# A change to a kernel

A Trainium2 kernel in Tile for eight cores. Each change is traced through the code before it is run; then its result is given, and at the end why.

## The inputs

From the reference program:

~~~python
D_MODEL = 1024
BATCH = 1
SEQ = 256
DEPTH = 2
HEAD_DIM = 64
RWKV_HEADS = (D_MODEL // 2) // HEAD_DIM
FOX_HEADS = (D_MODEL // 2) // HEAD_DIM
RWKV_WIDTH = RWKV_HEADS * HEAD_DIM
FOX_WIDTH = FOX_HEADS * HEAD_DIM
MIX_WIDTH = RWKV_WIDTH + FOX_WIDTH
DECAY_LORA = int(max(32, round(1.8 * RWKV_WIDTH ** 0.5 / 32) * 32))
AAA_LORA = int(max(32, round(1.8 * RWKV_WIDTH ** 0.5 / 32) * 32))
GATE_LORA = int(max(32, round(0.6 * RWKV_WIDTH ** 0.8 / 32) * 32))
RWKV_COLS = 3 * RWKV_WIDTH + DECAY_LORA + AAA_LORA + GATE_LORA
FOX_COLS = 3 * FOX_WIDTH + FOX_HEADS
IN_COLS = RWKV_COLS + FOX_COLS
FOX_BLOCK = 128
CONV_WIDTH = 31
D_FF = 2816
N_EXPERTS = 8
TOP_K = 2
D_FF_EXPERT = 3584
LN_EPS = 1e-5
GN_EPS = 64e-5
DEEPNORM_ALPHA = (2.0 * DEPTH) ** 0.25
DEEPNORM_BETA = (8.0 * DEPTH) ** -0.25
N_EVEN = (DEPTH + 1) // 2
N_ODD = DEPTH // 2
kernel_name = "hybrid_rwkv7_fox_conformer_moe_deepnorm"
~~~

## The kernel

This version passes the check below.

~~~python
import math
import numpy as np
import concourse.bass as bass
from concourse import mybir
F32 = mybir.dt.float32
BF16 = mybir.dt.bfloat16
F32R = mybir.dt.float32r
U32 = mybir.dt.uint32
ACT = mybir.ActivationFunctionType
ALU = mybir.AluOpType
AX = mybir.AxisListType
ALPHA = 4.0 ** 0.25
LN_EPS = 1e-5
GN_EPS = 64e-5
KAPPA = -math.exp(-0.5)
NB = 7
FFB = 512
def input_shard_spec():
    ax = ("core_a", "core_b", "hbm")
    return {
        "rwkv_w0": (None, ax),
        "rwkv_w_up": (None, None, ax),
        "rwkv_a0": (None, ax),
        "rwkv_a_up": (None, None, ax),
        "rwkv_g_up": (None, None, ax),
        "rwkv_k_k": (None, ax, None),
        "rwkv_k_a": (None, ax, None),
        "rwkv_r_k": (None, ax, None),
        "rwkv_gn_g": (None, ax, None),
        "rwkv_gn_b": (None, ax, None),
        "fox_b_f": (None, ax),
        "ffn_w_gate": (None, None, ax),
        "ffn_w_up": (None, None, ax),
        "ffn_w_down": (None, ax, None),
        "conv_w_dw": (None, None, ax),
        "conv_b_dw": (None, ax),
        "moe_w_gate": (None, None, None, ax),
        "moe_w_up": (None, None, None, ax),
        "moe_w_down": (None, None, ax, None),
    }
def _tables():
    import ml_dtypes
    i = np.arange(128)
    s, t = i[:, None], i[None, :]
    up = (s < t)
    upi = (s <= t)
    def within(b):
        return (s // b) == (t // b)
    u16 = up & within(16)
    off = [up & within(2 * b) & ~within(b) for b in (16, 32, 64)]
    ident = np.eye(128)
    masks = [ident, up, upi]
    for m in [u16] + off:
        masks += [m, m.T]
    sel = np.zeros((128, 64))
    for r in range(8):
        for p in range(16):
            for h in range(2):
                sel[16 * r + p, 32 * h + 16 * h + p] = 1.0
    neg = np.where(t > s, -1e30, 0.0)
    ones_up = up.astype(np.float64)
    qe = np.zeros((128, 128))
    for j in range(4):
        qe[j, 32 * j:32 * j + 32] = 1.0
    ahi = (ident * ALPHA).astype(ml_dtypes.bfloat16).astype(np.float64)
    alo = (ident * ALPHA - ahi).astype(ml_dtypes.bfloat16).astype(np.float64)
    tb = np.concatenate([m.astype(np.float64) for m in masks] + [sel, neg, ones_up, np.ones((128, 128)), qe, ahi, alo], axis=1)
    quarter = np.where((s % 32) == (t % 32), 0.25, 0.0)
    tf = np.concatenate([ident, np.ones((128, 128)), quarter], axis=1).astype(np.float32)
    return tb, tf
def kernel(tc, ins, outs):
    import ml_dtypes
    nc = tc.nc
    out = outs[0]
    tb_np, tf_np = _tables()
    tb_d = nc.inline_tensor(tb_np.astype(ml_dtypes.bfloat16), name="tabb")
    tf_d = nc.inline_tensor(tf_np, name="tabf")
    NTB = tb_np.shape[1]
    NTF = tf_np.shape[1]
    pid_s = nc.sync.partition_id()
    pid_a = nc.scalar.partition_id()
    pid_g = nc.gpsimd.partition_id()
    I = {k: v for k, v in ins.items()}
    big_cm = tc.sbuf_pool(name="big", bufs=1)
    big = big_cm.__enter__()
    ps_cm = tc.psum_pool(name="ps", bufs=8)
    psp = ps_cm.__enter__()
    cnt = [0]
    def ps(dt=F32):
        cnt[0] += 1
        n = 512 if dt == F32 else 1024
        return psp.tile([128, n], dt, name="ps%d" % cnt[0], tag="ps")
    BLK = 8192
    class Region:
        def __init__(self, base, size):
            self.base, self.size, self.cur = base, size, 0
        def tile(self, shape, dt, name):
            nb = int(np.prod(shape[1:])) * (2 if dt == BF16 else 4)
            nb = (nb + 31) // 32 * 32
            assert self.cur + nb <= self.size, (name, self.cur, nb, self.size)
            t = big.tile(list(shape), dt, name=name, offset=self.base + self.cur)
            self.cur += nb
            return t
        def reset(self, at=0):
            self.cur = at
    MW = 18 * BLK
    misc = Region(MW, 206 * 1024 - MW)
    regE = Region(5 * BLK, 8 * BLK)
    regC = Region(13 * BLK, 5 * BLK)
    PT = misc.tile
    TB = PT([128, NTB], BF16, "TB")
    TF = PT([128, NTF], F32, "TF")
    o = 0
    mk = {}
    TBO = {}
    for nme in ("ident", "up", "upi", "u16", "u16L", "o16", "o16L", "o32", "o32L", "o64", "o64L"):
        mk[nme] = TB[:, o:o + 128]
        TBO[nme] = o
        o += 128
    sel = [TB[:, o:o + 32], TB[:, o + 32:o + 64]]
    o += 64
    mk["neg"] = TB[:, o:o + 128]
    mk["cup"] = TB[:, o + 128:o + 256]
    onesb = TB[:, o + 256:o + 384]
    aI = [TB[:, o + 512:o + 640], TB[:, o + 640:o + 768]]
    identb = mk["ident"]
    identf, onesf, quarter = TF[:, 0:128], TF[:, 128:256], TF[:, 256:384]
    X3 = PT([128, 8, 256], BF16, "X3")
    E5 = PT([128, 2, 20], BF16, "E5")
    regZ = Region(misc.base + misc.cur, 28 * 512)
    misc.cur += 28 * 512
    ZT = regZ.tile
    D2 = [None, None]
    D2[1] = PT([128, 2, 1024], BF16, "D2b")
    d1 = [ZT([32, 8, 128], BF16, "d1a"), PT([32, 8, 128], BF16, "d1b")]
    pp = PT([128, 2, 1024], BF16, "pp")
    yall = PT([128, 2, 128], BF16, "yall")
    x_own = ZT([32, 1024], BF16, "x_own")
    lnq = PT([128, 9, 256], BF16, "lnq")
    pcol = PT([128, 60], BF16, "pcol")
    pc = PT([128, 60], F32, "pc")
    zeros = PT([128, 2], F32, "zeros")
    zq = PT([128, 256], F32, "zq")
    zq2 = PT([128, 256], F32, "zq2")
    xq = PT([128, 256], BF16, "xq")
    own5 = PT([32, 20], BF16, "own5")
    sm = PT([128, 64], F32, "sm")
    wr = PT([128, 8, 8], BF16, "wr")
    wA = regE.tile([128, 8, 545], BF16, "wA")
    xs = regE.tile([128, 2, 1024], BF16, "xs")
    xT = regE.tile([128, 8, 256], BF16, "xT")
    w_out = regE.tile([128, 8, 1024], BF16, "w_out")
    fg = regE.tile([128, 8, 352], BF16, "fg")
    fu = regE.tile([128, 8, 352], BF16, "fu")
    fd = regE.tile([128, 3, 1024], BF16, "fd")
    x1T = regE.tile([128, 8, 8, 32], BF16, "x1T")
    D2[0] = misc.tile([128, 2, 1024], BF16, "D2a")
    RT = regC.tile
    w_up = RT([128, 64], BF16, "w_up")
    g_up = RT([96, 64], BF16, "g_up")
    gnb = RT([128, 2, 64], BF16, "gnb")
    x_d = I["x"]
    win = I["mix_w_in"]
    mu_d = I["rwkv_mu"]
    def col(c, p0, n, src, eng=None, w=1):
        (eng or nc.gpsimd).dma_start(out=pcol[p0:p0 + n, c:c + w], in_=src)
    def colv(src1d):
        return src1d.unsqueeze(1)
    def wseg(dst, src):
        return nc.sync.dma_start(out=wA[:, :, dst[0]:dst[1]], in_=src.rearrange("(c p) f -> p c f", p=128))
    mhalf = PT([128, 1], F32, "mhalf")
    nc.vector.memset(pcol[:], 0.0)
    nc.vector.memset(mhalf[:], -0.5)
    onesr = RT([64, 256], F32, "onesr")
    nc.vector.memset(onesr[:], 1.0)
    nc.scalar.dma_start(out=TB[:, 0:128], in_=tb_d[:, 0:128])
    for h in range(2):
        nc.sync.dma_start(out=xs[:, h, :], in_=x_d[0, h * 128:(h + 1) * 128, :])
    wseg((192, 256), win[0, :, 1536:1600])
    wseg((128, 192), win[0, :, bass.ds(pid_s * 64 + 1024, 64)])
    wseg((0, 64), win[0, :, bass.ds(pid_s * 64 + 512, 64)])
    r_w = wseg((64, 128), win[0, :, bass.ds(pid_s * 64, 64)])
    col(1, 64, 64, colv(mu_d[0, 1536:1600]))
    col(1, 0, 64, colv(mu_d[0, bass.ds(pid_g * 64 + 1024, 64)]))
    nc.gpsimd.dma_start(out=w_up[64:96, :], in_=I["rwkv_w_up"][0])
    nc.gpsimd.dma_start(out=w_up[96:128, :], in_=I["rwkv_a_up"][0])
    col(0, 0, 64, colv(mu_d[0, bass.ds(pid_g * 64 + 512, 64)]))
    col(0, 64, 64, colv(mu_d[0, bass.ds(pid_g * 64, 64)]))
    for c_, n_ in ((6, "rwkv_k_a"), (7, "rwkv_r_k")):
        col(c_, 0, 64, colv(I[n_][0, 0, :]))
    col(2, 0, 96, colv(mu_d[0, 1600:1696]))
    nc.gpsimd.dma_start(out=g_up[:], in_=I["rwkv_g_up"][0])
    with tc.issue_after(r_w.ins):
        col(3, 0, 64, colv(I["rwkv_w0"][0, :]), nc.scalar)
        col(4, 0, 64, colv(I["rwkv_a0"][0, :]), nc.scalar)
        col(26, 0, 1, colv(I["fox_b_f"][0, :]), nc.scalar)
        col(5, 0, 64, colv(I["rwkv_k_k"][0, 0, :]), nc.scalar)
        nc.scalar.dma_start(out=wA[:, :, 544:545], in_=win[0, :, bass.ds(pid_a + 3232, 1)].rearrange("(c p) f -> p c f", p=128))
    nc.sync.dma_start(out=TF[:], in_=tf_d[:, :])
    for q in range(2):
        wseg((352 + 64 * q, 416 + 64 * q), win[0, :, bass.ds(pid_s * 64 + 1696 + 512 * q, 64)])
    nc.sync.dma_start(out=TB[:, 128:NTB], in_=tb_d[:, 128:NTB])
    wseg((480, 544), win[0, :, bass.ds(pid_s * 64 + 1696 + 1024, 64)])
    wseg((256, 352), win[0, :, 1600:1696])
    nc.gpsimd.dma_start(out=gnb[:, 0, :], in_=I["rwkv_gn_g"][0, :, :].broadcast_to([128, 64]))
    nc.gpsimd.dma_start(out=gnb[:, 1, :], in_=I["rwkv_gn_b"][0, :, :].broadcast_to([128, 64]))
    iot8 = PT([128, 8], F32, "iot8")
    nc.gpsimd.iota(iot8[:], [[1, 8]], base=0, channel_multiplier=0, allow_small_or_imprecise_dtypes=True)
    iotab = PT([128, 256], BF16, "iotab")
    nc.gpsimd.iota(iotab[:], [[1, 256]], base=1, channel_multiplier=0, allow_small_or_imprecise_dtypes=True)
    iota5 = PT([128, 512], F32, "iota5")
    nc.gpsimd.iota(iota5[:], [[1, 512]], base=0, channel_multiplier=0, allow_small_or_imprecise_dtypes=True)
    wo = I["mix_w_out"]
    nc.sync.dma_start(out=w_out[0:64], in_=wo[0, 0:512, :].rearrange("(r p) f -> p r f", p=64))
    nc.sync.dma_start(out=w_out[64:128], in_=wo[0, 512:1024, :].rearrange("(r p) f -> p r f", p=64))
    for h in range(2):
        nc.sync.dma_start(out=x_own[16 * h:16 * h + 16, :], in_=x_d[0, bass.ds(pid_s * 16 + 128 * h, 16), :])
    nc.sync.dma_start(out=fg[:], in_=I["ffn_w_gate"][0].rearrange("(c p) f -> p c f", p=128))
    nc.sync.dma_start(out=fu[:], in_=I["ffn_w_up"][0].rearrange("(c p) f -> p c f", p=128))
    nc.sync.dma_start(out=fd[:, 0:2, :], in_=I["ffn_w_down"][0, 0:256, :].rearrange("(c p) f -> p c f", p=128))
    nc.sync.dma_start(out=fd[0:96, 2, :], in_=I["ffn_w_down"][0, 256:352, :])
    names = ["mix_ln_g", "mix_ln_b", "ffn_ln_g", "ffn_ln_b", "conv_b_pw2", "conv_post_ln_g", "conv_post_ln_b", "moe_ln_g", "moe_ln_b"]
    for n, nm in enumerate(names):
        nc.sync.dma_start(out=lnq[:, n, :], in_=I[nm][0].rearrange("(j f) -> j f", j=4).unsqueeze(1).broadcast_to([4, 32, 256]))
    col2 = PT([128, 60], BF16, "pcol2")
    pc2 = PT([128, 60], F32, "pc2")
    nc.vector.memset(col2[:], 0.0)
    nc.sync.dma_start(out=col2[:, 0:1], in_=colv(I["conv_b_pw1"][0, bass.ds(pid_s * 128, 128)]))
    nc.sync.dma_start(out=col2[:, 1:2], in_=colv(I["conv_b_pw1"][0, bass.ds(pid_s * 128 + 1024, 128)]))
    nc.sync.dma_start(out=col2[:, 2:10], in_=I["conv_ln_g"][0].rearrange("(c p) -> p c", p=128))
    nc.sync.dma_start(out=col2[:, 10:18], in_=I["conv_ln_b"][0].rearrange("(c p) -> p c", p=128))
    nc.sync.dma_start(out=col2[:, 18:49], in_=I["conv_w_dw"][0].rearrange("j c -> c j"))
    bdw = PT([1, 128], BF16, "bdw")
    nc.sync.dma_start(out=bdw[:], in_=I["conv_b_dw"][:, :])
    nc.sync.dma_start(out=wr[:], in_=I["moe_w_router"][0].rearrange("(c p) e -> p c e", p=128))
    def gate(d, g):
        if g is not None:
            tc.add_manual_dep(d.ins, g.ins.name, mybir.DependencyInfo(mybir.DependencyClass.Sync, mybir.DependencyReason.DATA), reason="pace")
    blk = {}
    NSL = 15
    def load_blk(i, g=None):
        e, k = i // 3, i % 3
        off = (i % NSL) * BLK
        if k < 2:
            if k == 0:
                t = big.tile([128, 8, 896], BF16, name="blk%d" % i, offset=off)
            else:
                t = blk[i - 1]
            src = I["moe_w_gate" if k == 0 else "moe_w_up"][0, e].rearrange("(c p) f -> p c f", p=128)
            gate(nc.sync.dma_start(out=t[:, :, 448 * k:448 * k + 448], in_=src), g)
        else:
            t = big.tile([128, 4, 1024], BF16, name="blk%d" % i, offset=off)
            wd_ = I["moe_w_down"][0, e]
            gate(nc.sync.dma_start(out=t[:, 0:3, :], in_=wd_[64:448, :].rearrange("(c p) f -> p c f", p=128)), g)
            gate(nc.sync.dma_start(out=t[:, 3, :], in_=wd_[0:128, :]), g)
        blk[i] = t
    load_blk(0)
    cc_cm = tc.collective(
        replica_groups=[list(range(8))],
        shared_outs=[d1[0][:], x1T[:], D2[0][:], d1[1][:], X3[:], D2[1][:]], sems=8)
    mm = nc.tensor.matmul
    tr = nc.tensor.transpose
    def transpose_x(src, dst, dve=False, q=False):
        for hc in range(2):
            for h in range(2):
                pt = ps(BF16)
                for c in range(4):
                    cc_ = hc * 4 + c
                    g_ = tr(pt[:, c * 128:(c + 1) * 128], tokcols(src, h, cc_) if q else src[:, h, cc_ * 128:(cc_ + 1) * 128], identb)
                o_ = dst[:, hc * 4:hc * 4 + 4, h * 128:(h + 1) * 128]
                i_ = pt[:, 0:512].rearrange("p (c t) -> p c t", c=4)
                if h == 0 or dve:
                    nc.vector.tensor_copy(o_, i_)
                else:
                    nc.scalar.copy(o_, i_)
        return g_
    identr = RT([128, 128], F32R, "identr")
    ones_r = RT([128, 64], F32R, "ones_r")
    def proj(c0, n, pout, po=0):
        for c in range(8):
            mm(pout[po:po + n, 0:256], wA[:, c, c0:c0 + n], xT[:, c, :], start=(c == 0), stop=(c == 7))
    dummy = RT([1, 1], F32, "dummy")
    omu = RT([128, 4], F32, "omu")
    hw = RT([128, 4], F32, "hw")
    kk2 = RT([64, 2], F32R, "kk2")
    cs = RT([64, 257], F32, "cs")
    zrow = ZT([1, 3, 256], F32, "zrow")
    vwa = RT([128, 256], F32, "vwa")
    kr = RT([128, 256], F32, "kr")
    wdad = RT([128, 256], BF16, "wdad")
    thw = RT([64, 256], F32, "thw")
    tha = RT([64, 256], F32, "tha")
    k0 = kr[0:64, :]
    sq = RT([64, 256], F32R, "sq")
    mb = RT([64, 6], F32, "mb")
    KH = KAPPA * 0.5
    Et = RT([64, 2, 129], F32, "Et")
    En = RT([64, 256], F32, "En")
    rn = RT([128, 2], F32, "rn")
    dg = RT([128, 2, 128], F32R, "dg")
    r0 = RT([64, 256], F32, "r0")
    kkn = RT([64, 256], F32, "kkn")
    uu = RT([64, 256], F32, "uu")
    k2 = RT([64, 256], F32, "k2")
    b2 = RT([64, 256], F32, "b2")
    KR = RT([64, 2, 2, 128], F32R, "KR")
    Bn = RT([64, 256], F32R, "Bn")
    Kk = RT([64, 256], F32R, "Kk")
    qk = ZT([64, 2, 256], BF16, "qk")
    V = nc.vector
    A_ = nc.scalar.activation
    def c2(ap):
        return ap.rearrange("p (c t) -> p c t", c=2)
    def pcc(a, b):
        V.tensor_copy(pc[:, a:b], pcol[:, a:b])
    def om(i):
        V.tensor_scalar(omu[:, i:i + 1], pc[:, i:i + 1], -1.0, 1.0, ALU.mult, ALU.add)
    def sh1(pg, n, ci, dst):
        return A_(dst[0:n, :], pg[0:n, 0:256], ACT.Identity, scale=omu[0:n, ci:ci + 1])
    def sh2(pg, n, ci, dst):
        return V.scalar_tensor_tensor(dst[0:n, 1:256], pg[0:n, 0:255], pc[0:n, ci:ci + 1], dst[0:n, 1:256], ALU.mult, ALU.add)
    def shift(pg, n, ci, dst):
        sh1(pg, n, ci, dst)
        return sh2(pg, n, ci, dst)
    early = tc.manual_schedule(engines={mybir.EngineType.PE, mybir.EngineType.DVE, mybir.EngineType.Activation, mybir.EngineType.Pool})
    early.__enter__()
    V.memset(cs[:, 0:1], 0.0)
    A_(dummy[:], mhalf[0:1, :], ACT.Exp)
    transpose_x(xs, xT, dve=True)
    pcc(1, 2)
    om(1)
    p2 = ps()
    proj(128, 128, p2)
    p1 = ps()
    proj(0, 128, p1)
    sh1(p2, 128, 1, vwa)
    pcc(3, 5)
    V.tensor_scalar(hw[0:64, 0:2], pc[0:64, 3:5], 0.5, None, ALU.mult)
    pcc(0, 1)
    om(0)
    sh2(p2, 128, 1, vwa)
    A_(wdad[64:96, :], vwa[64:96, :], ACT.Tanh)
    V.tensor_copy(wdad[96:128, :], vwa[96:128, :])
    pw = ps()
    mm(pw[0:64, 0:256], w_up[64:96, :], wdad[64:96, :], start=True, stop=True)
    pa = ps()
    mm(pa[0:64, 0:256], w_up[96:128, :], wdad[96:128, :], start=True, stop=True, tile_position=(96, 0))
    pcc(5, 6)
    V.tensor_tensor(kk2[:, 0:1], pc[0:64, 5:6], pc[0:64, 5:6], ALU.mult)
    V.tensor_tensor(kk2[:, 1:2], pc[0:64, 5:6], pc[0:64, 5:6], ALU.mult)
    pcc(26, 27)
    sh1(p1, 128, 0, kr)
    A_(thw[:], pw[0:64, 0:256], ACT.Tanh, scale=0.5, bias=hw[0:64, 0:1])
    A_(tha[:], pa[0:64, 0:256], ACT.Tanh, scale=0.5, bias=hw[0:64, 1:2])
    sh2(p1, 128, 0, kr)
    V.tensor_tensor(sq[:], k0, k0, ALU.mult)
    pss = ps()
    pF = ps()
    p4 = ps()
    for c in range(8):
        if c == 7:
            for i in range(2):
                mm(pss[:, 2 * i:2 * i + 2], sq[:, 128 * i:128 * i + 128], kk2[:], start=True, stop=True)
        mm(pF[0:1, 0:256], wA[:, c, 544:545], xT[:, c, :], start=(c == 0), stop=(c == 7))
    V.tensor_tensor_scan(cs[:, 1:257], onesr[:], thw[:], 0.0, ALU.add, ALU.add)
    V.tensor_scalar(rn[:], pss[:, 0:4:2], 1e-24, None, ALU.max)
    pow_i = nc.gpsimd.tensor_tensor(rn[:], rn[:], mhalf[:].broadcast_to([128, 2]), ALU.pow)
    mids = cs[:, 64:257:128]
    V.tensor_scalar(mb[:, 0:2], mids, -KH, None, ALU.mult)
    V.tensor_scalar(mb[:, 2:4], mids, KH, None, ALU.mult)
    V.tensor_scalar(mb[:, 4:5], cs[:, 192:193], cs[:, 64:65], KH, ALU.subtract, ALU.mult)
    pcc(6, 8)
    V.tensor_scalar(hw[0:64, 2:3], pc[0:64, 6:7], 0.5, None, ALU.mult)
    V.tensor_scalar(hw[0:64, 3:4], pc[0:64, 6:7], -0.5, 1.0, ALU.mult, ALU.add)
    nc.gpsimd.tensor_scalar(uu[:], tha[:], hw[0:64, 2:3], hw[0:64, 3:4], ALU.mult, ALU.add)
    nc.gpsimd.tensor_tensor(k2[:], k0, uu[:], ALU.mult)
    nc.scalar.copy(r0[:], kr[64:128, :])
    for i in range(2):
        A_(En[:, 128 * i:128 * i + 128], cs[:, 128 * i + 1:128 * i + 129], ACT.Exp, scale=-KH, bias=mb[:, 2 + i:3 + i])
        A_(Et[:, i, :], cs[:, 128 * i:128 * i + 129], ACT.Exp, scale=KH, bias=mb[:, i:i + 1])
    A_(mb[:, 5:6], mb[:, 4:5], ACT.Exp)
    nc.gpsimd.tensor_tensor(Kk[:], k2[:], En[:], ALU.mult)
    V.tensor_copy(identr[:], identf)
    V.tensor_copy(ones_r[:], onesf[:, 0:64])
    for i in range(2):
        V.tensor_scalar(dg[:, i, :], identf, rn[:, i:i + 1], None, ALU.mult)
    V.tensor_scalar(zrow[:, 0], pF[0:1, 0:256], pc[0:1, 26:27], None, ALU.add)
    A_(zrow[:, 1], zrow[:, 0], ACT.Abs)
    A_(zrow[:, 1], zrow[:, 1], ACT.Exp, scale=-1.0)
    V.tensor_tensor(KR[:, :, 1, :], c2(r0[:]), Et[:, :, 1:129], ALU.mult)
    pbc = ps()
    for c in range(8):
        if c == 7:
            mm(pbc[0:64, 0:256], ones_r[:], dg[:].rearrange("p a b -> p (a b)"), start=True, stop=True)
        mm(p4[:, 0:256], wA[:, c, 352:480], xT[:, c, :], start=(c == 0), stop=(c == 7))
    pM = [ps(), ps()]
    pB = [ps(), ps()]
    p53 = ps()
    for h in range(2):
        for c in range(8):
            mm(p53[:, 64 * h:64 * h + 64], xT[:, c, 128 * h:128 * h + 128], wA[:, c, 480:544], start=(c == 0), stop=(c == 7), skip_group_check=True)
    for c in range(8):
        mm(p53[0:96, 256:512], wA[:, c, 256:352], xT[:, c, :], start=(c == 0), stop=(c == 7), skip_group_check=True)
    for _ in range(2):
        mm(pB[1][:, 0:512], identb, wA[:, 0, 0:512], start=True, stop=True)
    nc.scalar.activation(qk[:, 0], p4[0:64, 0:256], ACT.Copy, scale=0.125)
    nc.scalar.copy(qk[:, 1], p4[64:128, 0:256])
    A_(zrow[:, 1], zrow[:, 1], ACT.Ln, bias=1.0)
    A_(dummy[:], mhalf[0:1, :], ACT.Exp)
    V.scalar_tensor_tensor(kkn[:], k0, pc[0:64, 5:6], pbc[0:64, 0:256], ALU.mult, ALU.mult)
    V.scalar_tensor_tensor(b2[:], tha[:], 1.0, kkn[:], ALU.add, ALU.mult)
    V.scalar_tensor_tensor(Bn[:], b2[:], -0.5, En[:], ALU.mult, ALU.mult)
    V.tensor_tensor(KR[:, :, 0, :], c2(kkn[:]), Et[:, :, 0:128], ALU.mult)
    pcc(2, 3)
    om(2)
    ch = [slice(0, 128), slice(128, 256)]
    fl = lambda ap: ap.rearrange("p a b -> p (a b)")
    for i in range(2):
        mm(pM[i][:, 128:256], KR[:, i, 0, :], Bn[:, ch[i]], start=True, stop=True)
        mm(pM[i][:, 0:128], Bn[:, ch[i]], KR[:, i, 0, :], start=True, stop=True)
    def two(ap):
        return ap.rearrange("p (a t) -> p a t", a=2)
    ML = [[None] * 4 for _ in range(2)]
    LO = [[None] * 3 for _ in range(2)]
    for i in range(2):
        for l in range(4):
            ML[i][l] = RT([128, 2, 128], F32R, "ML%d_%d" % (i, l))
        for l in range(3):
            LO[i][l] = RT([128, 2, 128], F32R, "LO%d_%d" % (i, l))
    RT3 = Region(3 * BLK, 2 * BLK).tile
    PP = [[RT3([128, 2, 128], F32R, "PP%d_%d" % (i, l)) for l in range(2)] for i in range(2)]
    WV = [ML[0][0], ML[1][0]]
    A24 = RT3([128, 2, 2, 128], F32R, "A24")
    A3 = RT3([128, 2, 128], F32R, "A3")
    m16 = TB[:, TBO["u16"]:TBO["u16"] + 256].rearrange("p (a t) -> p a t", a=2)
    for i in range(2):
        nc.vector.tensor_tensor(ML[i][0][:], two(pM[i][:, 0:256]), m16, ALU.mult)
    rawM = [RT3([128, 256], F32, "rawM%d" % i) for i in range(2)]
    def ev(i, o_, i_):
        if i == 0:
            nc.vector.tensor_copy(o_, i_)
        else:
            nc.scalar.copy(o_, i_)
    cur = [0, 0]
    def diag2(p):
        return p[:].rearrange("p (a t) -> p a t", a=4)[:, 0:4:3, :]
    def addP(i, lA, rA, lB, rB, last=False):
        pq = ps()
        old, new = PP[i][cur[i]], PP[i][1 - cur[i]]
        dv = i == 0
        mm(pq[:, 0:256], lA, rA, start=True, stop=dv, skip_group_check=True)
        if not dv:
            mm(pq[:, 0:256], identr[:], fl(old[:]), start=False, stop=True, skip_group_check=True)
        if not last:
            mm(pq[:, 256:512], lB, rB, start=True, stop=dv, skip_group_check=True)
            if not dv:
                mm(pq[:, 256:512], identr[:], fl(old[:]), start=False, stop=True, skip_group_check=True)
        src = pq[:, 0:128] if last else diag2(pq)
        d = new[:, 0, :] if last else new[:]
        o_ = old[:, 0, :] if last else old[:]
        if dv:
            nc.vector.tensor_tensor(d, src, o_, ALU.add)
        else:
            nc.scalar.copy(d, src)
        cur[i] = 1 - cur[i]
    def upd(i, ml):
        old = PP[i][cur[i]]
        addP(i, ml[:, 1, :], fl(old[:]), old[:, 0, :], fl(ml[:]))
    def sqr(i, lv):
        o_ = ML[i][lv]
        pm = ps()
        mm(pm[:, 0:256], o_[:, 1, :], fl(o_[:]), start=True, stop=True)
        mm(pm[:, 256:512], o_[:, 0, :], fl(o_[:]), start=True, stop=True)
        ev(i, ML[i][lv + 1][:], diag2(pm))
    def mW(i, l):
        old = PP[i][cur[i]]
        pm = ps()
        mm(pm[:, 0:256], LO[i][l][:, 1, :], fl(old[:]), start=True, stop=True)
        mm(pm[:, 256:512], LO[i][l][:, 0, :], fl(old[:]), start=True, stop=True)
        ev(i, WV[i][:], diag2(pm))
    def mP(i, l):
        old = PP[i][cur[i]]
        addP(i, old[:, 1, :], fl(WV[i][:]), old[:, 0, :], fl(WV[i][:]), last=(l == 2))
    fxs = [None, None]
    def fox1(h):
        n = 128 * (h + 1)
        pS2 = ps()
        qs = slice(128 * h, 128 * h + 128)
        mm(pS2[:, 0:256], qk[:, 0, qs], qk[:, 1, :], start=True, stop=False)
        mm(pS2[:, 128 * h:128 * h + 128], identb, mk["neg"], start=False, stop=False, skip_group_check=True)
        mm(pS2[:, 0:256], zr[:, 0, qs], zr[:, 2, :], start=False, stop=False)
        mm(pS2[:, 0:256], zr[:, 2, qs], zr[:, 1, :], start=False, stop=True)
        fs = ZT([128, 4], F32, "fs%d" % h)
        nc.vector.reduce_max(fs[:, 0:1], pS2[:, 0:n], axis=AX.X, negate=True)
        Pe = regE.tile([128, 256], BF16, "Pe%d" % h)
        nc.scalar.activation(Pe[:, 0:n], pS2[:, 0:n], ACT.Exp, bias=fs[:, 0:1], accum_out=fs[:, 1:2])
        nc.vector.reciprocal(fs[:, 2:3], fs[:, 1:2])
        fxs[h] = (n, fs, Pe)
    def fox2(h):
        n, fs, Pe = fxs[h]
        pT = ps(BF16)
        for kb in range(h + 1):
            tr(pT[:, 128 * kb:128 * kb + 128], Pe[:, 128 * kb:128 * kb + 128], identb)
        PeT = regE.tile([128, 256], BF16, "PeT%d" % h)
        nc.vector.tensor_copy(PeT[:, 0:n], pT[:, 0:n])
        fxs[h] = (n, fs, PeT)
    def fox3(h):
        n, fs, PeT = fxs[h]
        pO = ps()
        for kb in range(h + 1):
            mm(pO[:, 0:64], PeT[:, 128 * kb:128 * kb + 128], vf[:, kb, :], start=(kb == 0), stop=(kb == h))
        nc.vector.tensor_scalar(yall[:, h, 64:128], pO[:, 0:64], fs[:, 2:3], None, ALU.mult)
    for i in range(2):
        sqr(i, 0)
    for i in range(2):
        lm_a = nc.scalar.copy(rawM[i][:], pM[i][:, 0:256])
    for i in range(2):
        lm_p = nc.gpsimd.tensor_tensor(PP[i][0][:], ML[i][0][:], identf.unsqueeze(1).broadcast_to([128, 2, 128]), ALU.add)
    for i in range(2):
        mm(pB[i][:, 256:384], Bn[:, ch[i]], KR[:, i, 1, :], start=True, stop=True)
        mm(pB[i][:, 0:256], Kk[:, ch[i]], fl(KR[:, i]), start=True, stop=True)
    if True:
        nc.vector.scalar_tensor_tensor(zrow[:, 2], zrow[:, 0], 0.0, zrow[:, 1], ALU.min, ALU.subtract)
    zr = ZT([1, 3, 256], F32R, "zr")
    nc.vector.tensor_scalar(zr[:, 2], onesr[0:1, :], 1.0, None, ALU.mult)
    lm_v = nc.vector.tensor_tensor_scan(zr[:, 0], onesr[0:1, :], zrow[:, 2], 0.0, ALU.mult, ALU.add)
    early.__exit__(None, None, None)
    early = tc.manual_schedule(engines={mybir.EngineType.PE})
    early.__enter__()
    nc.vector.tensor_scalar(zr[:, 1], zr[:, 0], -1.0, None, ALU.mult)
    vf = ZT([128, 2, 64], BF16, "vf")
    with tc.issue_after(lm_a.ins):
        nc.scalar.copy(vf[:].rearrange("p a b -> p (a b)"), p53[:, 0:128])
    for i in range(2):
        sqr(i, 1)
    for i in range(2):
        upd(i, ML[i][1])
    for l, b in enumerate((16, 32, 64)):
        m_ = TB[:, TBO["o%d" % b]:TBO["o%d" % b] + 256].rearrange("p (a t) -> p a t", a=2)
        for i in range(2):
            nc.gpsimd.tensor_tensor(LO[i][l][:], two(rawM[i][:]), m_, ALU.mult)
    pv = ps()
    for i in range(2):
        tr(pv[:, 64 * i:64 * i + 64], vwa[0:64, 128 * i:128 * i + 128], identf[0:64, 0:64])
    tr(pv[:, 128:192], Bn[:, 0:128].bitcast(F32), identf[0:64, 0:64])
    tr(pv[:, 192:256], Kk[:, 0:128].bitcast(F32), identf[0:64, 0:64])
    VBK = RT3([128, 4, 64], F32R, "VBK")
    nc.scalar.copy(VBK[:].rearrange("p a b -> p (a b)"), pv[:, 0:256])
    gd = ZT([96, 256], F32, "gd")
    with tc.issue_after(lm_a.ins), tc.issue_after(lm_v.ins):
        shift(p53[:, 256:512], 96, 2, gd)
    nc.scalar.activation(gd[:], gd[:], ACT.Tanh, scale=0.5)
    gdb = ZT([96, 256], BF16, "gdb")
    nc.scalar.activation(gdb[:], gd[:], ACT.Copy, scale=0.5, bias=0.5)
    rk = RT3([64, 256], F32, "rk")
    with tc.issue_after(lm_p.ins):
        nc.gpsimd.tensor_tensor(rk[:], r0[:], k2[:], ALU.mult)
    for i in range(2):
        sqr(i, 2)
    for i in range(2):
        upd(i, ML[i][2])
    fox1(0)
    for i in range(2):
        nc.vector.tensor_tensor(fl(A24[:, i]), pB[i][:, 0:256], TB[:, 128:384], ALU.mult)
        nc.vector.tensor_tensor(A3[:, i, :], pB[i][:, 256:384], mk["upi"], ALU.mult)
    pS = ps()
    for i in range(2):
        mm(pS[:, i:i + 1], rk[:, 128 * i:128 * i + 128], pc[0:64, 7:8], start=True, stop=True)
    srk = RT3([128, 2], F32, "srk")
    nc.vector.tensor_copy(srk[:], pS[:, 0:2])
    pg = ps()
    for i in range(2):
        mm(pg[:, 64 * i:64 * i + 64], gdb[:, 128 * i:128 * i + 128], g_up[:], start=True, stop=True)
    gt = ZT([128, 2, 64], F32, "gt")
    nc.scalar.copy(gt[:].rearrange("p a b -> p (a b)"), pg[:, 0:128])
    G1 = RT3([128, 2, 64], F32, "G1")
    B1 = RT3([128, 2, 64], F32, "B1")
    nc.gpsimd.tensor_tensor(G1[:], gt[:], gnb[:, 0:1, :].broadcast_to([128, 2, 64]), ALU.mult)
    for i in range(2):
        nc.vector.scalar_tensor_tensor(B1[:, i, :], VBK[:, i, :].bitcast(F32), srk[:, i:i + 1], gnb[:, 1, :], ALU.mult, ALU.add)
    nc.gpsimd.tensor_tensor(B1[:], B1[:], gt[:], ALU.mult)
    for i in range(2):
        upd(i, ML[i][3])
    fox1(1)
    for i in range(2):
        mW(i, 0)
    U = RT3([128, 2, 64], F32R, "U")
    Xs = RT3([128, 2, 64], F32R, "Xs")
    px0 = ps()
    mm(px0[:, 0:64], A24[:, 0, 0, :], VBK[:, 0, :], start=True, stop=True)
    nc.vector.tensor_copy(Xs[:, 0, :], px0[:, 0:64])
    for i in range(2):
        mP(i, 0)
    fox2(0)
    for i in range(2):
        mW(i, 1)
    fox3(0)
    for i in range(2):
        mP(i, 1)
    fox2(1)
    for i in range(2):
        mW(i, 2)
    fox3(1)
    for i in range(2):
        mP(i, 2)
    S0 = RT3([64, 64], F32R, "S0")
    yw = RT3([128, 2, 64], F32, "yw")
    st6 = RT3([128, 2, 8], F32, "st6")
    for i in range(2):
        if i == 1:
            px = ps()
            mm(px[:, 0:64], A24[:, i, 0, :], VBK[:, i, :], start=True, stop=False)
            mm(px[:, 0:64], KR[:, i, 0, :], S0[:], start=False, stop=True)
            nc.vector.tensor_copy(Xs[:, i, :], px[:, 0:64])
        pu = ps()
        mm(pu[:, 0:64], PP[i][cur[i]][:, 0, :], Xs[:, i, :], start=True, stop=True)
        nc.vector.tensor_copy(U[:, i, :], pu[:, 0:64])
        if i == 0:
            pst = ps()
            mm(pst[0:64, 0:64], VBK[:, 3, :], VBK[:, 0, :], start=True, stop=False)
            mm(pst[0:64, 0:64], VBK[:, 2, :], U[:, 0, :], start=False, stop=True)
            nc.vector.tensor_scalar(S0[:], pst[0:64, 0:64], mb[:, 5:6], None, ALU.mult)
        py = ps()
        mm(py[:, 0:64], A24[:, i, 1, :], VBK[:, i, :], start=True, stop=False)
        if i == 1:
            mm(py[:, 0:64], KR[:, i, 1, :], S0[:], start=False, stop=False)
        mm(py[:, 0:64], A3[:, i], U[:, i, :], start=False, stop=True)
        nc.vector.bn_stats(st6[:, i, 0:6], py[:, 0:64])
        nc.vector.bn_aggr(st6[:, i, 6:8], st6[:, i, 0:6])
        nc.vector.tensor_scalar(st6[:, i, 7:8], st6[:, i, 7:8], GN_EPS, None, ALU.add)
        pw_i = nc.gpsimd.tensor_tensor(st6[:, i, 7:8], st6[:, i, 7:8], mhalf[:], ALU.pow)
        nc.vector.scalar_tensor_tensor(yw[:, i, :], py[:, 0:64], st6[:, i, 6:7], G1[:, i, :], ALU.subtract, ALU.mult)
        e0 = nc.vector.scalar_tensor_tensor(yall[:, i, 0:64], yw[:, i, :], st6[:, i, 7:8], B1[:, i, :], ALU.mult, ALU.add)
    early.__exit__(None, None, None)
    cc = cc_cm.__enter__()
    S_ = cc.sems
    def exchange(k, dst, src, **kw):
        inc = cc.remote_dma_broadcast_einops(dst, src, remote_sem=S_[k], **kw)
        cc.wait_inc(S_[k], inc, acquire=[dst])
    exchange(0, d1[0][:], yall[:], rearrange="R (S p) h f -> S (h p) R f")
    row_g = [None]
    def warm(n):
        junk = ps()
        for _ in range(n):
            mm(junk[:], identb, TB[:, 0:512], start=True, stop=True)
    msch = tc.manual_schedule(engines={mybir.EngineType.PE})
    msch.__enter__()
    def row_to_T(src, name):
        pt = ps(BF16)
        for c in range(8):
            row_g[0] = tr(pt[:, 32 * c:32 * c + 32], src[:, 128 * c:128 * c + 128] if len(src.shape) == 2 else src[:, c, :], identb[0:32, 0:32])
        return pt
    def resid_q(first=False, bias=None):
        pz = ps()
        for a in range(2):
            if first:
                for j in range(4):
                    mm(pz[32 * j:32 * j + 32, 0:256], aI[a][0:32, 0:32], x_own[:, 256 * j:256 * j + 256], start=(a == 0), stop=False, tile_position=(0, 32 * j), skip_group_check=True)
            else:
                mm(pz[:, 0:256], aI[a], xq[:], start=(a == 0), stop=False, skip_group_check=True)
        if bias is not None:
            mm(pz[:, 0:256], identb, lnq[:, bias, :], start=False, stop=False, skip_group_check=True)
        return pz
    def dense_q(pz, lT, w):
        for c in range(8):
            for j in range(4):
                mm(pz[32 * j:32 * j + 32, 0:256], lT[:, 32 * c:32 * c + 32], w[:, c, 256 * j:256 * j + 256],
                   start=False, stop=(c == 7), tile_position=(0, 32 * j), skip_group_check=True)
    def ln_q(pz, gi, bi, w=(0, 0)):
        if w[0]:
            warm(w[0])
        g = nc.vector.bn_stats(sm[:, 0:6], pz[:, 0:256])
        nc.vector.bn_aggr(sm[:, 6:8], sm[:, 0:6])
        nc.vector.scalar_tensor_tensor(sm[:, 7:8], sm[:, 6:7], sm[:, 6:7], sm[:, 7:8], ALU.mult, ALU.add)
        pst = ps()
        mm(pst[:, 0:2], quarter, sm[:, 6:8], start=True, stop=True)
        if w[1]:
            warm(w[1])
        nc.vector.tensor_copy(sm[:, 8:10], pst[:, 0:2])
        nc.vector.tensor_tensor(sm[:, 10:11], sm[:, 8:9], sm[:, 8:9], ALU.mult)
        v_ = nc.vector.tensor_scalar(sm[:, 11:12], sm[:, 9:10], sm[:, 10:11], LN_EPS, ALU.subtract, ALU.add)
        nc.gpsimd.tensor_tensor(sm[:, 12:13], sm[:, 11:12], mhalf[:], ALU.pow)
        with tc.issue_after(v_.ins):
            nc.vector.scalar_tensor_tensor(zq2[:], pz[:, 0:256], sm[:, 8:9], lnq[:, gi, :], ALU.subtract, ALU.mult)
        nc.vector.scalar_tensor_tensor(xq[:], zq2[:], sm[:, 12:13], lnq[:, bi, :], ALU.mult, ALU.add)
        return g
    def gather(k, X):
        exchange(k, X, xq[:], repeat="R (x p) f -> S (R p) x f", sizes={"x": 8})
    xqT = PT([128, 256], BF16, "xqT")
    def xq_T():
        ptx = ps(BF16)
        for c in range(2):
            tr(ptx[:, 0:256].rearrange("p (j c t) -> p c j t", j=4, c=2)[:, c], xq[:, 128 * c:128 * c + 128], identb)
        return nc.vector.tensor_copy(xqT[:], ptx[:, 0:256])
    def gather_T(k, XT):
        g = xq_T()
        exchange(k, XT, xqT[:], repeat="R p f -> S p R f")
        if k == 3:
            warm(7)
        return g
    def rhp(ap):
        return ap.rearrange("n (r h p) -> n r h p", r=8, h=2)
    def hrp(ap):
        return ap.rearrange("n (h r p) -> n r h p", r=8, h=2)
    def tokcols(X, h, c):
        return X[:, 2 * (c // 2) + h, 128 * (c % 2):128 * (c % 2) + 128]
    aT = PT([128, 256], BF16, "aT")
    pz = resid_q(first=True)
    pt = row_to_T(d1[0], "y")
    regC.reset()
    pw1 = RT([128, 8, 256], BF16, "pw1")
    x2T = RT([128, 8, 8, 32], BF16, "x2T")
    hp = RT([128, 288], BF16, "hp")
    hc = RT([128, 2, 128], BF16, "hc")
    diag = RT([128, 31, 128], BF16, "diag")
    cn = RT([32, 1024], BF16, "cn")
    pw2 = RT([128, 8, 1024], BF16, "pw2")
    w1 = I["conv_w_pw1"]
    for a in range(2):
        gate(nc.sync.dma_start(out=pw1[:, :, 128 * a:128 * a + 128], in_=w1[0, :, bass.ds(pid_s * 128 + 1024 * a, 128)].rearrange("(c p) f -> p c f", p=128)), e0)
    load_blk(1, e0)
    nc.vector.tensor_copy(pc2[:], col2[:])
    for j in range(31):
        nc.scalar.activation(diag[:, j, :], identb, ACT.Copy, scale=pc2[:, 18 + j:19 + j])
    nc.vector.tensor_copy(aT[:], pt[:, 0:256])
    dense_q(pz, aT, w_out)
    ln_q(pz, 0, 1)
    g1_ = gather_T(1, x1T[:].rearrange("p r c t -> p r (c t)"))
    hT = regE.tile([128, 3, 256], BF16, "hTf")
    sg = regE.tile([128, 2, 256], F32, "sgf")
    fw = (128, 128, 96)
    for i in (2, 3, 4, 5):
        load_blk(i, g1_)
    for t in range(3):
        pgu = ps()
        n = fw[t]
        for a, w in enumerate((fg, fu)):
            for c in range(8):
                g_ = mm(pgu[0:n, 256 * a:256 * a + 256], w[:, c, 128 * t:128 * t + n], x1T[:, :, c, :], start=(c == 0), stop=(c == 7))
        nc.scalar.activation(sg[0:n, t % 2], pgu[0:n, 0:256], ACT.Silu)
        nc.vector.tensor_tensor(hrp(hT[0:n, t, :]), rhp(sg[0:n, t % 2]), rhp(pgu[0:n, 256:512]), ALU.mult)
    pds = [ps() for _ in range(4)]
    for t in range(3):
        for h in range(2):
            for q in range(2):
                n = fw[t]
                pd = pds[2 * h + q]
                mm(pd[:], hT[0:n, t, 128 * h:128 * h + 128], fd[0:n, t, 512 * q:512 * q + 512], start=(t == 0), stop=(t == 2))
                if t == 2:
                    if q == 0:
                        g2_ = nc.vector.tensor_copy(pp[:, h, 0:512], pd[:])
                    else:
                        nc.scalar.copy(pp[:, h, 512:1024], pd[:])
    exchange(2, D2[0][:], pp[:], rearrange="R (S p) h f -> S (R p) h f")
    def sum_q(D):
        pz = resid_q()
        for h in range(2):
            for j in range(4):
                row_g[0] = mm(pz[32 * j:32 * j + 32, 0:256], sel[h], D[:, h, 256 * j:256 * j + 256], start=False, stop=(h == 1), tile_position=(0, 32 * j), skip_group_check=True)
        return pz
    pz = sum_q(D2[0])
    msch.__exit__(None, None, None)
    cc_cm.__exit__(None, None, None)
    cc_cm = tc.collective(replica_groups=[list(range(8))], shared_outs=[x2T[:], d1[1][:], X3[:], D2[1][:], D2[0][:], E5[:]], sems=6)
    cc = cc_cm.__enter__()
    S_ = [None] * 3 + list(cc.sems)
    msch = tc.manual_schedule(engines={mybir.EngineType.PE})
    msch.__enter__()
    load_blk(6, ln_q(pz, 2, 3, (2, 4)))
    g3_ = gather_T(3, x2T[:].rearrange("p r c t -> p r (c t)"))
    pca, pcg = ps(), ps()
    for c in range(8):
        g_ = mm(pcg[:, 0:256], pw1[:, c, 128:256], x2T[:, :, c, :], start=(c == 0), stop=(c == 7))
    for c in range(8):
        mm(pca[:, 0:256], pw1[:, c, 0:128], x2T[:, :, c, :], start=(c == 0), stop=(c == 7))
    gate(nc.sync.dma_start(out=pw2[:], in_=I["conv_w_pw2"][0].rearrange("(c p) f -> p c f", p=128)), g3_)
    load_blk(7, g3_)
    hb = PT([128, 4], F32, "hb")
    nc.vector.tensor_scalar(hb[:, 0:2], pc2[:, 0:2], 0.5, None, ALU.mult)
    nc.vector.memset(hp[:, 0:32], 0.0)
    nc.scalar.activation(hrp(zq[:]), rhp(pcg[:, 0:256]), ACT.Tanh, scale=0.5, bias=hb[:, 1:2])
    nc.vector.tensor_scalar(hrp(zq2[:]), rhp(pca[:, 0:256]), 0.5, hb[:, 0:1], ALU.mult, ALU.add)
    nc.vector.scalar_tensor_tensor(hp[:, 32:288], zq[:], 1.0, zq2[:], ALU.add, ALU.mult)
    for h in range(2):
        pc_ = ps()
        mm(pc_[:, 0:128], onesb[0:1, :], bdw[:], start=True, stop=False)
        for j in range(31):
            o0 = 2 + j + 128 * h
            mm(pc_[:, 0:128], hp[:, o0:o0 + 128], diag[:, j, :], start=False, stop=(j == 30))
        g4_ = nc.vector.tensor_copy(hc[:, h, :], pc_[:, 0:128])
    exchange(4, d1[1][:], hc[:], rearrange="R (S p) h f -> S (h p) R f")
    dd = d1[1][:].rearrange("p r f -> p (r f)")
    for q in range(2):
        nc.vector.bn_stats(sm[0:32, 16 + 6 * q:22 + 6 * q], dd[:, 512 * q:512 * q + 512])
    for i in (8, 9, 10):
        load_blk(i, g4_)
    nc.vector.bn_aggr(sm[0:32, 28:30], sm[0:32, 16:28])
    nc.vector.tensor_scalar(sm[0:32, 29:30], sm[0:32, 29:30], LN_EPS, None, ALU.add)
    nc.gpsimd.tensor_tensor(sm[0:32, 30:31], sm[0:32, 29:30], mhalf[0:32, :], ALU.pow)
    nc.vector.tensor_scalar(cn[:], dd, sm[0:32, 28:29], sm[0:32, 30:31], ALU.subtract, ALU.mult)
    pz = resid_q(bias=4)
    pt = row_to_T(cn, "cn")
    aT2 = PT([128, 256], BF16, "aT2")
    for c in range(8):
        nc.scalar.activation(aT2[:, 32 * c:32 * c + 32], pt[:, 32 * c:32 * c + 32], ACT.Silu, scale=pc2[:, 2 + c:3 + c], bias=pc2[:, 10 + c:11 + c])
    dense_q(pz, aT2, pw2)
    ln_q(pz, 5, 6)
    gather(5, X3[:])
    xq_T()
    plg = ps()
    for j in range(4):
        for c in range(2):
            mm(plg[0:32, 0:8], xqT[:, 64 * j + 32 * c:64 * j + 32 * c + 32], wr[:, 2 * j + c, :], start=(j + c == 0), stop=(j + c == 4))
    rt = PT([32, 8], F32, "rt")
    ri = PT([32, 8], U32, "ri")
    rf = PT([32, 2], F32, "rf")
    dl = PT([32, 1], F32, "dl")
    nc.vector.max(rt[:], plg[0:32, 0:8])
    nc.vector.max_index(ri[:], rt[:], plg[0:32, 0:8])
    nc.vector.tensor_copy(rf[:], ri[:, 0:2])
    nc.vector.tensor_tensor(own5[:, 0:16].rearrange("p (k e) -> p k e", k=2), iot8[0:32, :].unsqueeze(1).broadcast_to([32, 2, 8]), rf[:].unsqueeze(2).broadcast_to([32, 2, 8]), ALU.is_equal)
    nc.vector.tensor_tensor(dl[:], rt[:, 0:1], rt[:, 1:2], ALU.subtract)
    nc.vector.tensor_copy(own5[:, 16:17], dl[:])
    g5_ = nc.vector.tensor_tensor(own5[:, 17:18], dl[:], own5[:, 16:17], ALU.subtract)
    nc.gpsimd.memset(own5[:, 18:20], 0.0)
    exchange(8, E5[:], own5[:], repeat="R (h p) f -> S (R p) h f", sizes={"h": 2})
    warm(4)
    msch.__exit__(None, None, None)
    CR = {e: [e.to_reg(v) for v in (1, 2, 256)] for e in (nc.tensor, nc.vector, nc.scalar)}
    regS = Region(15 * BLK, 3 * BLK)
    mg = PT([128, 2, 2, 8], F32, "mg")
    gk = PT([128, 2, 2], F32, "gk")
    th = PT([128, 2, 2], F32, "th")
    base = PT([128, 9], F32, "base")
    nc.gpsimd.memset(base[:], 0.0)
    cnti = PT([1, 2, 8], mybir.dt.int32, "cnti")
    me = E5[:, :, 0:16].rearrange("p h (k e) -> p h k e", k=2)
    mb16 = PT([128, 2, 8], BF16, "mb16")
    nc.vector.tensor_tensor(mb16[:], me[:, :, 0, :], me[:, :, 1, :], ALU.add)
    for i in (11, 12, 13, 14):
        load_blk(i, g5_)
    ppos = ps()
    mm(ppos[:, 0:8], mk["cup"], mb16[:, 0, :], start=True, stop=True)
    mm(ppos[:, 8:16], mk["cup"], mb16[:, 1, :], start=True, stop=False)
    mm(ppos[:, 8:16], onesb, mb16[:, 0, :], start=False, stop=True)
    pct = ps()
    for h in range(2):
        mm(pct[:, 0:8], onesb, mb16[:, h, :], start=(h == 0), stop=(h == 1))
    nc.vector.tensor_scalar(cnti[:, 0, :], pct[0:1, 0:8], 1.0, None, ALU.max)
    nc.vector.tensor_tensor_scan(base[:, 1:9], onesf[:, 0:8], pct[:, 0:8], 0.0, ALU.mult, ALU.add)
    nc.vector.tensor_copy(cnti[:, 1, :], base[0:1, 0:8])
    posm = PT([128, 2, 8], F32, "posm")
    nc.vector.scalar_tensor_tensor(posm[:], ppos[:, 0:16].rearrange("p (h e) -> p h e", h=2), 1.0, mb16[:], ALU.add, ALU.mult)
    Pd = regS.tile([128, 4, 2, 256], BF16, "Pd")
    xgs = [regS.tile([128, 8, 256], BF16, "xg%d" % q) for q in range(2)]
    yT = regS.tile([128, 8, 768], BF16, "yT")
    regZ.reset()
    hms = [ZT([128, 4, 256], BF16, "hm%d" % q) for q in range(2)]
    sgs = ZT([128, 4, 256], BF16, "sg2")
    ups = ZT([128, 4, 256], BF16, "up2")
    PdT = ZT([128, 4, 256], BF16, "PdT")
    ysts = [PT([128, 8, 256], BF16, "yst%d" % q) for q in range(2)]
    for q in range(2):
        with tc.issue_after(pw_i.ins):
            nc.gpsimd.memset(ysts[q][:], 0.0)
    Pg = [ZT([128, 2, 512], BF16, "Pg%d" % k) for k in range(2)]
    with tc.issue_after(pw_i.ins):
        nc.gpsimd.memset(sgs[:], 0.0)
        nc.gpsimd.memset(ups[:], 0.0)
    for q in range(2):
        nc.gpsimd.memset(hms[q][64:128, 3, :], 0.0)
    SR = {}
    ci = cnti[:].rearrange("p a e -> p (a e)")
    BS = {}
    def shapes(e, et):
        _, vals = nc.values_load_multi_w_load_instructions(ci, [et], min_val=0, max_val=512, skip_runtime_bounds_check_because="counts and their prefix sums are at most 512")
        for x in range(8):
            BS[e, x] = (vals[x], vals[8 + x])
    def shape_of(x):
        for e in (nc.tensor, nc.scalar, nc.vector):
            c1, c2, c256 = CR[e]
            n = BS[e, x][0]
            rs = [e.shape_register(4 * x + q) for q in range(2)]
            e.move_shape(rs, [[(c1, n)], [(c1, n), (c256, c2)]])
            SR[e, x] = rs
    BP = []
    def dy(e, x, ap, k=0):
        return ap.shape_from_register(SR[e, x][k])
    def disp_mask(x):
        for h in range(2):
            nc.vector.tensor_scalar(Pd[:, x % 4, h, :], iotab[:], posm[:, h, x:x + 1], None, ALU.is_equal)
    def disp_T():
        for j in range(4):
            pt = ps()
            for h in range(2):
                for k in range(2):
                    mm(pt[:, 128 * h:128 * h + 128], Pg[k][:, h, 128 * j:128 * j + 128], identb, start=(k == 0), stop=(k == 1))
            nc.scalar.copy(PdT[:, j, :], pt[:, 0:256])
    def disp(x):
        shape_of(x)
        xg = xgs[x % 2]
        for cp in range(4):
            pgx = ps()
            for k in range(2):
                c = 2 * cp + k
                for h in range(2):
                    mm(dy(nc.tensor, x, pgx[:, 256 * k:256 * k + 256]), tokcols(X3, h, c), dy(nc.tensor, x, Pd[:, x % 4, h, :]), start=(h == 0), stop=(h == 1))
            o_, i_ = xg[:, 2 * cp:2 * cp + 2, :], two(pgx[:])
            if cp % 2 == 0:
                nc.vector.tensor_copy(dy(nc.vector, x, o_, 1), dy(nc.vector, x, i_, 1))
            else:
                nc.scalar.activation(dy(nc.scalar, x, o_, 1), dy(nc.scalar, x, i_, 1), ACT.Copy)
    evl = [None]
    def gup(x):
        xg, hm = xgs[x % 2], hms[x % 2]
        gu = blk[3 * x]
        def tile_(po, w):
            for c in range(8):
                mm(dy(nc.tensor, x, po), w(c), dy(nc.tensor, x, xg[:, c, :]), start=(c == 0), stop=(c == 7))
        def silu(o_, i_, k=0):
            nc.scalar.activation(dy(nc.scalar, x, o_, k), dy(nc.scalar, x, i_, k), ACT.Silu)
        def win(k):
            return lambda c: gu[:, c, 128 * k:128 * k + 128]
        bA, bB, bC, bD = ps(), ps(), ps(), ps()
        for k in range(2):
            tile_(bA[:, 256 * k:256 * k + 256], win(k))
        A, B = two(bA[:]), two(bB[:])
        silu(sgs[0:64, 0:2, :], A[64:128], 1)
        silu(sgs[64:128, 0, :], A[0:64, 1])
        silu(sgs[0:64, 3, :], A[0:64, 0])
        for k in range(2):
            tile_(bB[:, 256 * k:256 * k + 256], win(2 + k))
        silu(sgs[64:128, 1:3, :], B[0:64], 1)
        silu(sgs[0:64, 2, :], B[64:128, 0])
        nc.vector.tensor_copy(dy(nc.vector, x, ups[0:64, 3, :]), dy(nc.vector, x, B[64:128, 1]))
        for k in range(2):
            tile_(bC[:, 256 * k:256 * k + 256], win(4 + k))
        nc.vector.tensor_copy(dy(nc.vector, x, ups[:, 0:2, :], 1), dy(nc.vector, x, two(bC[:]), 1))
        nc.vector.tensor_tensor(hm[:, 0:2, :], sgs[:, 0:2, :], ups[:, 0:2, :], ALU.mult)
        tile_(bD[:, 0:256], win(6))
        nc.vector.tensor_copy(dy(nc.vector, x, ups[:, 2, :]), dy(nc.vector, x, bD[:, 0:256]))
        nc.vector.tensor_tensor(hm[:, 2, :], sgs[:, 2, :], ups[:, 2, :], ALU.mult)
        evl[0] = nc.vector.tensor_tensor(hm[0:64, 3, :], sgs[0:64, 3, :], ups[0:64, 3, :], ALU.mult)
    def down(x):
        hm, wd, yst = hms[x % 2], blk[3 * x + 2], ysts[x % 2]
        for cp in range(4):
            pd = ps()
            for i in range(2):
                c = 2 * cp + i
                for k in range(4):
                    mm(dy(nc.tensor, x, pd[:, 256 * i:256 * i + 256]), wd[:, k, 128 * c:128 * c + 128], dy(nc.tensor, x, hm[:, k, :]), start=(k == 0), stop=(k == 3))
            e = nc.vector if cp % 2 == 0 else nc.scalar
            o_, i_ = dy(e, x, yst[:, 2 * cp:2 * cp + 2, :], 1), dy(e, x, two(pd[:]), 1)
            if cp % 2 == 0:
                nc.vector.tensor_copy(o_, i_)
            else:
                nc.scalar.activation(o_, i_, ACT.Copy)
                if x == 7:
                    evl[0] = nc.vector.tensor_copy(yT[:, 2 * cp - 2:2 * cp + 2, bass.ds(BS[nc.vector, x][1], 256)], yst[:, 2 * cp - 2:2 * cp + 2, :])
        if x < 6:
            nc.gpsimd.tensor_copy(yT[:, :, bass.ds(BP[0][x], 256)], yst[:])
        elif x == 6:
            nc.vector.tensor_copy(yT[:, :, bass.ds(BS[nc.vector, x][1], 256)], yst[:])
    msch = tc.manual_schedule(engines={mybir.EngineType.PE})
    msch.__enter__()
    shapes(nc.tensor, mybir.EngineType.PE)
    BP.append(nc.values_load_multi_w_load_instructions(cnti[:, 1, 0:7], [mybir.EngineType.Pool], min_val=0, max_val=512, skip_runtime_bounds_check_because="prefix sums of the counts are at most 512")[1])
    shapes(nc.scalar, mybir.EngineType.Activation)
    for x in range(3):
        disp_mask(x)
        if x == 1:
            shapes(nc.vector, mybir.EngineType.DVE)
    nc.vector.tensor_tensor(th[:, :, 0:1], E5[:, :, 16:17], E5[:, :, 17:18], ALU.add)
    nc.scalar.activation(th[:, :, 1:2], th[:, :, 0:1], ACT.Tanh, scale=0.5)
    nc.vector.tensor_scalar(gk[:, :, 0:1], th[:, :, 1:2], 0.5, 0.5, ALU.mult, ALU.add)
    nc.vector.tensor_scalar(gk[:, :, 1:2], th[:, :, 1:2], -0.5, 0.5, ALU.mult, ALU.add)
    gpos = PT([128, 2, 8], F32, "gpos")
    gs = PT([128, 2, 2], F32, "gs")
    nc.vector.tensor_tensor(gpos[:], ppos[:, 0:16].rearrange("p (h e) -> p h e", h=2), base[:, 0:8].unsqueeze(1).broadcast_to([128, 2, 8]), ALU.add)
    nc.vector.tensor_tensor(mg[:], me, gpos[:].unsqueeze(2).broadcast_to([128, 2, 2, 8]), ALU.mult)
    nc.vector.reduce_sum(gs[:].rearrange("p h k -> p (h k)"), mg[:].rearrange("p h k e -> p (h k) e"), axis=AX.X)
    disp(0)
    for x in range(8):
        if x < 7:
            disp(x + 1)
            if x < 5:
                disp_mask(x + 3)
        if x in (1, 2):
            pass
        gup(x)
        if x in (2, 3, 4, 5):
            h, k = x // 2 - 1, x % 2
            if True:
                nc.gpsimd.tensor_scalar(Pg[k][:, h, :], iota5[:], gs[:, h, k:k + 1], gk[:, h, k:k + 1], ALU.is_equal, ALU.mult)
        if x > 0:
            down(x - 1)
            if x - 1 < 3:
                for i in range(3):
                    load_blk(15 + 3 * (x - 1) + i)
    disp_T()
    down(7)
    ys = big.tile([128, 4, 1024], BF16, name="ys", offset=9 * BLK)
    def untr(j):
        for q in range(2):
            pt = ps(BF16)
            for c in range(4):
                tr(pt[:, 128 * c:128 * c + 128], yT[:, 4 * q + c, 128 * j:128 * j + 128], identb)
            if q == 0:
                nc.vector.tensor_copy(ys[:, j, 0:512], pt[:, 0:512])
            else:
                nc.scalar.copy(ys[:, j, 512:1024], pt[:, 0:512])
    warm(3)
    with tc.issue_after(evl[0].ins):
        untr(0)
    untr(1)
    cmb = [ps() for _ in range(4)]
    for j in range(4):
        for h in range(2):
            for q in range(2):
                c = cmb[2 * h + q]
                mm(c[:], PdT[:, j, 128 * h:128 * h + 128], ys[:, j, 512 * q:512 * q + 512], start=(j == 0), stop=(j == 3), skip_group_check=True)
                if j == 3:
                    if q == 0:
                        nc.vector.tensor_copy(pp[:, h, 0:512], c[:])
                    else:
                        nc.scalar.copy(pp[:, h, 512:1024], c[:])
        if j < 2:
            untr(j + 2)
    msch.__exit__(None, None, None)
    exchange(6, D2[1][:], pp[:], rearrange="R (S p) h f -> S (R p) h f")
    pz = sum_q(D2[1])
    ln_q(pz, 7, 8)
    xf = D2[0][:].rearrange("p h (a f) -> p (h a) f", f=256)
    gather(7, xf)
    nc.sync.dma_start(out=out[0].rearrange("(h q) (j f) -> q j h f", h=2, j=4), in_=xf.rearrange("p (j h) f -> p j h f", h=2))
    cc_cm.__exit__(None, None, None)
    ps_cm.__exit__(None, None, None)
    big_cm.__exit__(None, None, None)
~~~

## The check

Each version is built for the chip and then run in the instruction-level simulator with its race detector on. The run must end, and the outputs must be finite and agree with the reference within bounds. A version can fail by a data race, a semaphore race, a deadlock, NaN or inf, wrong values, a read of memory that it has not written, or a refusal by the build. The simulator fills memory that was never written with NaN and refuses most reads of bytes that still belong to an earlier tile. Tile gives a tile its slot at its first write; tiles of one tag take their slots in the order in which the code first writes them, while other ready work may be reordered; a deadlock over slots is found when the kernel is built.

## Change 1, to the kernel above

~~~diff
--- before.py
+++ after.py
@@ -252,7 +252,9 @@
             t = big.tile([128, 4, 1024], BF16, name="blk%d" % i, offset=off)
             wd_ = I["moe_w_down"][0, e]
             gate(nc.sync.dma_start(out=t[:, 0:3, :], in_=wd_[64:448, :].rearrange("(c p) f -> p c f", p=128)), g)
-            gate(nc.sync.dma_start(out=t[:, 3, :], in_=wd_[0:128, :]), g)
+            if i < NSL:
+                (nc.gpsimd if i < 8 else nc.vector).memset(t[64:128, 3, :], 0.0)
+            gate(nc.sync.dma_start(out=t[0:64, 3, :], in_=wd_[0:64, :]), g)
         blk[i] = t
     load_blk(0)
     cc_cm = tc.collective(
~~~

### Trace

1. The diff has one hunk, in `load_blk`, branch `k == 2`. (a) The DMA into `t[:, 3, :]` shrinks from 128 rows to `t[0:64, 3, :]`, source `wd_[0:64, :]`. (b) A memset of `t[64:128, 3, :]` is added under `if i < NSL`, on `nc.gpsimd` for i < 8 and on `nc.vector` otherwise. It touches the down-projection tiles only; no tag, semaphore name or PSUM bank changes.

2. Which calls are reached? k == 2 means i = 2, 5, 8, 11, 14, 17, 20, 23. With `NSL = 15`, i = 2 and 5 get a Pool memset, and i = 8, 11, 14 a Vector memset. For i = 17, 20, 23 the condition is false and no memset is issued.

3. Are the new operands legal? The destination is SBUF, bf16, 64 partitions from 64, 1024 elements wide, starting 6144 bytes into the tile, so element alignment holds. The Trainium skill's SBUF page lets every engine but TensorE write SBUF. The DMA shapes agree: 64 rows of 1024 on each side. This is legal.

4. Could the first-round memsets overrun live data? Slot 2 is bytes 16384 to 24576, with nothing earlier placed there. Slot 5 starts at `regE`'s base and overlaps `wA`. Slot 8 is regE bytes 24576 to 32768, inside `w_out` (16912 to 33296). Slot 11 is regE bytes 49152 to 57344, over the end of `fd` and over `x1T`. Slot 14 is regC bytes 8192 to 16384, over `hp`, `hc` and most of `diag`. The memset lacks the `g` pacing edge, but the tile release still orders it behind the accessors of the earlier tiles. The last uses (`dense_q` on `w_out`, the FFN matmuls, the depthwise loop and, for `hc`, `exchange(4, ...)`) precede `load_blk(8)`, `load_blk(11)` and `load_blk(14)` in the code, and none of them needs the new block. No cycle shows.

5. Do memset and DMA collide inside one tile? Memset rows are 64 to 127 of index 3; the DMAs write indices 0 to 2 on all rows and index 3 on rows 0 to 63. They are disjoint, so no order among them is required. The later matmul depends on all three.

6. Is the arithmetic right for x = 0? `down(0)` takes `wd = blk[2]` and, at k = 3, multiplies `wd[:, 3, 128 * c:128 * c + 128]` by `hm[:, 3, :]`, contraction 128. Rows 64 to 127 of `hm` are zero from `nc.gpsimd.memset(hms[q][64:128, 3, :], 0.0)`, and the weight rows are zero too. Rows 0 to 63 carry `wd_[0:64]`, as before. The sum is unchanged, and the same holds for x = 1 to 4 with blocks 5, 8, 11, 14.

7. What about x = 5? After `down(0)` the loop calls `load_blk(15)`, `load_blk(16)`, `load_blk(17)`. For 17, `off = (17 % 15) * 8192` = 16384, and `big.tile([128, 4, 1024], BF16, name="blk17", offset=off)` makes a fresh tile on slot 2. Its writes are `t[:, 0:3, :]` and `t[0:64, 3, :]`. Under the name blk17, nobody writes rows 64 to 127 of index 3, 2048 bytes per partition.

8. Who reads those bytes? `down(5)` has `wd = blk[17]` and for c = 0 to 7 at k = 3 loads `wd[:, 3, ...]` with all 128 partitions. The slice has no partition bound, and its `hm` operand spans 128 as well. The upper 64 rows are therefore read.

9. Could zeros left by blk2 serve? Physically slot 2 still holds blk2's memset zeros, since no other tile was placed there between the two. The values would be finite and harmless. Yet the bytes belong to blk2, an earlier tile, and the stated check refuses most reads of bytes that still belong to an earlier tile. Retained contents do not close this.

10. Do the other late blocks repeat it? Block 20 sits on slot 5 after blk5 and block 23 on slot 8 after blk8; `down(6)` and `down(7)` read them in the same way. Unaffected: gate/up blocks 15, 16, 18, 19, 21 and 22 write both halves of 448 columns completely.

11. Weighing: steps 3 to 6 leave the first five experts sound, and no schedule-dependent fault appears. Steps 7 to 9 give a certain read, on any order, of bytes that blk17 never wrote, first met in `down(5)`. The expected failure is a refused read of another tile's data. The remaining doubt is whether ownership passes over retained zeros at the same fixed offset.

Verdict before the run: it reads memory that it has not written, or goes out of bounds (chance of passing: 14 in 100).

### Result

The version read memory that it had not written, or went out of bounds.

~~~text
concourse.bass_interp.WorkerFailure: Worker process crashed during simulation: 1 (exit code 1), 2 (exit code 1), 3 (exit code 1), 4 (exit code 1), 5 (exit code 1), 6 (exit code 1), 7 (exit code 1), 8 (exit code 1)
Worker 1 raised RuntimeError: Attempt to read data for sbuf tensor blk17_1625 (id: 166) accessed memory that's potentially conflicting with
- blk2_787 (line 252, id: 128)
(The other workers' errors are in this exception's `raised`, and on stderr.)
~~~

## Trying a fix

Steps 7 to 9 found it: `blk17_1625` takes slot 2 from `blk2_787`, and `if i < NSL` leaves its rows 64 to 127 of index 3 unwritten. Step 10 names 20 and 23. Each new tile must write those rows itself, so dropping the condition mends all three and keeps the shorter DMA.

~~~diff
--- before.py
+++ after.py
@@ -253,6 +253,5 @@
             wd_ = I["moe_w_down"][0, e]
             gate(nc.sync.dma_start(out=t[:, 0:3, :], in_=wd_[64:448, :].rearrange("(c p) f -> p c f", p=128)), g)
-            if i < NSL:
-                (nc.gpsimd if i < 8 else nc.vector).memset(t[64:128, 3, :], 0.0)
+            (nc.gpsimd if i < 8 else nc.vector).memset(t[64:128, 3, :], 0.0)
             gate(nc.sync.dma_start(out=t[0:64, 3, :], in_=wd_[0:64, :]), g)
         blk[i] = t
~~~

Blocks 17, 20 and 23 now write every row that `down` reads. Their Vector memsets wait for the last matmuls of `down(0)`, `down(1)` and `down(2)`, which precede them in the code and need nothing from the new tiles, so no cycle arises. No space is added and the values stay zero. The remaining risk is the new wait in the Vector queue amid the expert loop, or a fault after `down(5)` hidden so far; both look small. Chance of passing: 91 in 100.

The patched version passed the check.

The run confirms that blocks 17, 20 and 23, once filled in full, pass the check; the patched version was not run on a chip. This cures the fault and keeps the shorter DMAs, but gives up filling only once: the Vector engine writes three more fills of zeros. "Each new tile must write those rows itself" is too strong: bounding both k = 3 operands in `down` to rows 0 to 63 would avoid the read, untested.

## Why change 1 failed

The deciding rule is the checker's: most reads of bytes that still belong to an earlier tile are refused, whatever they hold, and the matmul reads in `down` are among them. Before the change, the DMA from `wd_[0:128, :]` wrote all 128 rows of index 3 under each block's own name.

The physical bytes would have served: nothing in the code writes those rows between, and `hms[q][64:128, 3, :]` is zero too. By the code a chip would read zeros there, so only the checker objects; no chip was run. The three fills that the patch adds write zeros over those zeros: they meet the checker's rule and change no value.

The trace in hindsight. Steps 7 to 9 decided it. The message settles the doubt left in step 11: ownership does not pass over retained zeros at one offset.

Step 4 is false in "inside `w_out` (16912 to 33296)" as to the numbers: `Region.tile` rounds the 8720 bytes of `wA` up to 8736, so `w_out` runs from 16928 to 33312. Slot 8 still lies inside it, and the verdict does not change.

To carry over. When a partial write is completed by a one-time fill of a fixed slot, check whether later rounds create a new tile at that offset: for most reads, matmul weights among them, the checker wants every byte that is read from the new tile written under its own name, even where the old contents would serve.
